# A change to a kernel

A Trainium2 kernel in raw Bass for eight cores. Each change is traced through the code before it is run; then its result is given, and at the end why.

## The inputs

From the reference program:

~~~python
D_MODEL = 1024
BATCH = 4
SEQ = 4096
DEPTH = 1
HEAD_DIM = 64
HEADS_PER_GROUP = D_MODEL // 128
ATT_GROUPS = ((128, 1), (512, 4), (2048, 16))
N_ATT_GROUPS = len(ATT_GROUPS)
N_ATT_HEADS = N_ATT_GROUPS * HEADS_PER_GROUP
ATT_WIDTH = N_ATT_HEADS * HEAD_DIM
ATT_OUT_WIDTH = HEADS_PER_GROUP * HEAD_DIM
ROT_DIM = HEAD_DIM // 4
ROPE_THETA = 500000.0
Q_BLOCK = 128
POOL_WINDOWS = (2, 4, 8, 16)
POOL_GROUPS = len(POOL_WINDOWS)
POOL_GROUP_WIDTH = D_MODEL // 8
POOL_WIDTH = POOL_GROUPS * POOL_GROUP_WIDTH
IN_WIDTH = 3 * ATT_WIDTH + POOL_WIDTH + 2 * D_MODEL
D_FF = -(-8 * D_MODEL // (3 * 256)) * 256
NORM_EPS = 1e-6
kernel_name = "hybrid_dilated_attn_pool_gated_block"
def setup_inputs(seed: int = 0) -> dict:
    key = jax.random.key(seed)
    ks = jax.random.split(key, 16)
    f32 = jnp.float32
    def dense(k, shape, fan_in):
        return jax.random.normal(k, shape, f32) * (fan_in ** -0.5)
    def gain(k, shape):
        return jnp.ones(shape, f32) + 0.02 * jax.random.normal(k, shape, f32)
    return {
        "x": jax.random.normal(ks[0], (BATCH, SEQ, D_MODEL), f32),
        "norm_mix": gain(ks[1], (DEPTH, D_MODEL)),
        "w_in": dense(ks[2], (DEPTH, D_MODEL, IN_WIDTH), D_MODEL),
        "w_pool_group": dense(ks[3], (DEPTH, POOL_GROUPS, POOL_GROUP_WIDTH, POOL_GROUP_WIDTH), POOL_GROUP_WIDTH),
        "pool_scale": gain(ks[4], (DEPTH, POOL_WIDTH)),
        "w_att_branch": dense(ks[5], (DEPTH, ATT_OUT_WIDTH, D_MODEL), ATT_OUT_WIDTH),
        "w_pool_branch": dense(ks[6], (DEPTH, POOL_WIDTH, D_MODEL), POOL_WIDTH),
        "w_out": dense(ks[7], (DEPTH, D_MODEL, D_MODEL), D_MODEL),
        "norm_ffn": gain(ks[8], (DEPTH, D_MODEL)),
        "w_ffn_gate": dense(ks[9], (DEPTH, D_MODEL, D_FF), D_MODEL),
        "w_ffn_up": dense(ks[10], (DEPTH, D_MODEL, D_FF), D_MODEL),
        "w_ffn_down": dense(ks[11], (DEPTH, D_FF, D_MODEL), D_FF),
        "norm_final": gain(ks[12], (D_MODEL,)),
    }
~~~

## The kernel

This version passes the check below. Parts that the changes do not touch are left out, as marked.

~~~python
import numpy as np
import concourse.bass as bass
import concourse.mybir as mybir
from concourse.bass_utils import run_bass_kernel_spmd
from contextlib import ExitStack
F32 = mybir.dt.float32
BF16 = mybir.dt.bfloat16
ALU = mybir.AluOpType
AF = mybir.ActivationFunctionType
D = 1024
S = 4096
NT = 2048
DFF = 2816
NJ = 22
EPS = 1e-6
# ... lines 16 to 25 stand in the diff
ACC = A0 + 14112
WP = A0 + 18208
PT = A0 + 21280
RP, RPS, RT1, RT2 = A0 + 22816, A0 + 23584, A0 + 24352, A0 + 24736
# ... lines 30 to 38 stand in the diff
class Tok:
    __slots__ = ("sem", "val")
    def __init__(self, sem, val):
        self.sem, self.val = sem, val
class DSem:
    def __init__(self, sem):
        self.sem, self.cnt = sem, 0
class Prog:
    ENGS = ("pe", "act", "dve", "pool", "sp")
    CE = ("pe", "act", "dve", "pool")
    def __init__(self, nc, es):
        self.nc, self.es = nc, es
        self.ops = {e: [] for e in self.ENGS}
        self.esem = {e: es.enter_context(nc.semaphore("es_" + e)) for e in self.CE}
        self.ecnt = {e: 0 for e in self.CE}
# ... lines 54 to 56 left out
    def dsem(self):
        self.nsem += 1
        return DSem(self.es.enter_context(self.nc.semaphore(f"ds{self.nsem}")))
    def _waits(self, eng, after):
        waits = []
        for t in after:
# ... lines 63 to 68 left out
            waits.append((t.sem, t.val))
        return waits
    def op(self, eng, fn, after=()):
        waits = self._waits(eng, after)
        self.ecnt[eng] += 1
        self.ops[eng].append((waits, fn, (self.esem[eng], 1)))
        return Tok(self.esem[eng], self.ecnt[eng])
    def dma(self, q, out, in_, ds, after=()):
        waits = self._waits(q, after)
        ds.cnt += 16
        self.ops[q].append((waits, lambda e: e.dma_start(out=out, in_=in_), (ds.sem, 16)))
        t = Tok(ds.sem, ds.cnt)
        self.dma_out.append(t)
        return t
    def wait(self, eng, after):
        waits = self._waits(eng, after)
        if waits:
            self.ops[eng].append((waits, None, None))
    def barrier(self):
        best = {}
        for t in self.dma_out:
            if id(t.sem) not in best or best[id(t.sem)].val < t.val:
                best[id(t.sem)] = t
        toks = [Tok(self.esem[e], self.ecnt[e]) for e in self.CE if self.ecnt[e] > 0] + list(best.values())
        self.dma_out = []
        for e in self.ENGS:
            self.wait(e, toks)
    def emit(self):
        with self.nc.Block() as block:
            for e, deco in (("pe", block.tensor), ("act", block.scalar), ("dve", block.vector),
                            ("pool", block.gpsimd), ("sp", block.sync)):
                ops = self.ops[e]
                def body(eng, ops=ops):
                    for waits, fn, inc in ops:
                        for s, v in waits:
                            eng.wait_ge(s, v)
                        if fn is not None:
                            ins = fn(eng)
                            if inc is not None:
                                ins.then_inc(inc[0], inc[1])
                deco(body)
# ... lines 110 to 126 left out
def build_program():
    nc = bass.Bass("TRN2", target_bir_lowering=False)
    dr = lambda n, s, k="ExternalInput": nc.dram_tensor(n, list(s), F32, kind=k).ap()
    T = dict(
        x=dr("x", [128, 8 * 4096]), w_in=dr("w_in", [128, 8 * 7168]), tab=dr("tab", [128, 7488]), cst=dr("cst", [128, 128]),
        msk=dr("msk", [128, 1024]), wpg=dr("wpg", [128, 512]), wab=dr("wab", [128, 4 * D]), wpb=dr("wpb", [128, 4 * D]),
        wout=dr("wout", [128, 8 * D]), wgu=dr("wgu", [128, 16 * DFF]), wd=dr("wd", [128, 8 * DFF]),
        oT=dr("oT", [D, NT], "ExternalOutput"),
        rin=nc.dram_tensor("rin", [2, 32 * 6144], BF16, kind="Internal").ap(),
        rout=nc.dram_tensor("rout", [2, 32 * 6144], BF16, kind="Internal").ap())
    with ExitStack() as es:
        P = Prog(nc, es)
# ... lines 139 to 141 left out
def _body(nc, es, P, T):
    x, w_in, tab, cst, msk, wpg, wab, wpb, wout, wgu, wd, oT, rin, rout = [
        T[k] for k in ("x", "w_in", "tab", "cst", "msk", "wpg", "wab", "wpb", "wout", "wgu", "wd", "oT", "rin", "rout")]
    nview = [0]
    def at(name, off, n, dt):
        return nc.alloc_sbuf_tensor_at(name, [128, n], dt, offset=BASE + 4 * off)[:, :]
    ps_s = es.enter_context(nc.psum_tensor("ps_s", [128, 1024], F32))
    ps_o = es.enter_context(nc.psum_tensor("ps_o", [128, 1024], F32))
    ps_p = es.enter_context(nc.psum_tensor("ps_p", [128, 2048], F32))
    PSB = [ps_s[:, 0:512], ps_s[:, 512:1024], ps_o[:, 0:512], ps_o[:, 512:1024]] + \
          [ps_p[:, 512 * i:512 * i + 512] for i in range(4)]
    def f32(name, off, n):
        nview[0] += 1
        return at(f"{name}{nview[0]}", off, n, F32)
    def bf(name, off, n):
        nview[0] += 1
        return at(f"{name}{nview[0]}", off, n, BF16)
    def mm(out, lhsT, rhs, start, stop, after=()):
        return P.op("pe", lambda e: e.matmul(out, lhsT=lhsT, rhs=rhs, start=start, stop=stop), after)
    def mmx(out, lhsT, rhs, start, stop, after=()):
        return P.op("pe", lambda e: e.matmul(out, lhsT=lhsT, rhs=rhs, start=start, stop=stop,
                                             skip_group_check=True), after)
    def act(out, in_, func, after=(), **kw):
        return P.op("act", lambda e: e.activation(out=out, in_=in_, func=func, **kw), after)
    def tt(out, in0, in1, op, after=()):
        return P.op("dve", lambda e: e.tensor_tensor(out=out, in0=in0, in1=in1, op=op), after)
    def stt(out, in0, scalar, in1, op0, op1, after=()):
        return P.op("dve", lambda e: e.scalar_tensor_tensor(out=out, in0=in0, scalar=scalar, in1=in1,
                                                            op0=op0, op1=op1), after)
    uth = at("uth", UT_H, 16384, BF16).rearrange("p (c t) -> p c t", c=8)
    uto = at("uto", UT_O, 16384, BF16).rearrange("p (c t) -> p c t", c=8)
    att = at("att", ATT, 8192, BF16).rearrange("p (c t) -> p c t", c=4)
    cstv = at("cst_s", CST, 128, F32)
    mskv = at("msk_s", MSK, 1024, BF16)
    onev = at("one_s", ONE, 128, BF16)
    tabv = at("tab_s", TABO, 7488, BF16)
    wpv = [at(f"wp{i}", o, 3072, BF16).rearrange("p (c n) -> p c n", c=8) for i, o in enumerate((WP, WP + 1536, WP2))]
    t_cst = P.dma("sp", cstv, cst, P.dsem())
    t_one = P.op("dve", lambda e: e.memset(onev, 1.0))
    def tile_of(w, o, c, n):
        return w[:, o:o + c * n].rearrange("p (c n) -> p c n", c=c)
    d_wp = [P.dsem() for _ in range(3)]
    d_tab = [P.dsem() for _ in range(3)]
    t_wp = [P.dma("pool", wpv[u], tile_of(w_in, 3072 * u, 8, 384), d_wp[u]) for u in range(2)]
    t_msk = P.dma("pool", mskv, msk, P.dsem())
    def load_tab(g, after):
        c = slice(TOFF[g], TOFF[g] + LQK[g] // 2)
        return P.dma("pool", tabv[:, c], tab[:, c], d_tab[g], after=after)
    bank_free = [None] * 4
    nbank = [0]
    def take_bank():
        k = nbank[0] % 4
        nbank[0] += 1
        return k, PSB[4 + k]
    xbuf = [at("xs0", ATT, 4096, F32), at("xs1", ACC, 4096, F32), at("xs2", QK_OFF[2], 4096, F32)]
    rsv = [at(f"rs{j}", NTMP + 512 * j, 512, F32) for j in range(2)]
    d_x = [P.dsem() for _ in PIECES]
    t_u = [None] * len(PIECES)
# ... lines 200 to 206 stand in the diff
    def squares(i):
        ts = []
        for c in range(8):
            o, p = u_of(i)[:, c, :], piece[i][:, c, :]
            ts.append(tt(o, p, p, ALU.mult, after=[t_ld[i]]) if i == 0 and c % 2 else
                      act(o, p, AF.Square, after=[t_ld[i]]))
        return ts
    def normalize(i, ts):
        n = PIECES[i][1]
        k, ps = take_bank()
        t = None
        for c in range(8):
            t = mm(ps[:, 0:n], onev, u_of(i)[:, c, :], c == 0, c == 7, after=[ts[c], t_one, bank_free[k]])
        r = rsv[i % 2][:, 0:n]
        t_ln = act(r, ps[:, 0:n], AF.Ln, after=[t, t_cst, t_u[i - 2] if i > 1 else None], scale=1.0 / D,
                   bias=cstv[:, 96:97])
        bank_free[k] = t_ln
        t = act(r, r, AF.Exp, after=[t_ln], scale=-0.5)
        for c in range(8):
            t_uc[i][c] = t_u[i] = stt(u_of(i)[:, c, :], piece[i][:, c, :], cstv[:, c:c + 1], r, ALU.mult, ALU.mult,
                                      after=[t])
    qk = [at(f"qk{g}", QK_OFF[g], LQK[g], BF16) for g in range(3)]
    vs = [at(f"v{g}", V_OFF[g], NBLK[g] * 192, BF16).rearrange("p (b k) -> p b k", k=192) for g in range(3)]
    acc = [at(f"acc{e}", ACC + 2048 * e, 2048, F32) for e in range(2)]
# ... lines 231 to 236 stand in the diff
        t_ones[g] = P.op("dve", lambda e: e.memset(vs[g][:, :, 64:128], 1.0), after)
    slot_free = [None] * 3
    t_v = [None] * 12
    t_rope = [None] * 12
    def qk_item(u, wcol, src, col, n, dst, d, i_src=None):
        def emit():
            k, ps = take_bank()
            t = None
            for c in range(8):
                t = mm(ps[:, 0:n], wpv[u % 3][:, c, wcol:wcol + 128], src[:, c, col:col + n], c == 0, c == 7,
                       after=[t_wp[u], bank_free[k], t_uc[i_src][c] if i_src is not None else None])
            bank_free[k] = act(dst, by_residue(ps[:, 0:n], d), AF.Copy, after=[t, slot_free[u % 3]])
        return emit
    def v_item(u, batch, i_src=None):
        g = u % 3
        d = GROUPS[g][1]
        def emit():
            k, ps = take_bank()
            t = None
            for i, (b, src, s0) in enumerate(batch):
                for c in range(8):
                    t = mm(ps[:, i * 128:(i + 1) * 128], src[:, c, s0:s0 + 127 * d + 1:d], wpv[u % 3][:, c, 256:384],
                           c == 0, c == 7, after=[t_wp[u], bank_free[k], t_uc[i_src][c] if i_src is not None else None])
            nb, b0 = len(batch), batch[0][0]
            by = batch[1][0] - b0 if nb > 1 else 1
            outv = vs[g][:, b0:b0 + by * (nb - 1) + 1:by, :].rearrange("p b (h k) -> p b h k", k=64)[:, :, 0:3:2, :]
            inv = ps[:, 0:nb * 128].rearrange("p (b h k) -> p b h k", b=nb, h=2)
            if u < 2:
                t_v[u] = bank_free[k] = P.op("dve", lambda e: e.tensor_copy(out=outv, in_=inv), [t, slot_free[g]])
            else:
                t_v[u] = bank_free[k] = act(outv, inv, AF.Copy, after=[t, slot_free[g]])
        return emit
    d_r = [P.dsem() for _ in range(4)]
    rope_free = [None]
    def rope_gather(u):
# ... lines 272 to 276 left out
        t_q = Tok(P.esem["act"], P.ecnt["act"])
        for e in range(2):
            t = P.dma("sp", rows[16 * e:16 * e + 16, :], qk[g][64 * e:64 * e + 16, :], d_r[0], after=[t_q])
        t2 = P.dma("sp", rp[:, 0:n // 4], fine, d_r[1], after=[t, rope_free[0]])
        for e in range(2):
            for h in range(2):
# ... lines 283 to 304 stand in the diff
        rope_free[0] = ts
    def v_blocks(g):
        d = GROUPS[g][1]
        blocks = []
        for b in range(16):
            r, qb = divmod(b, 16 // d)
            blocks.append((b, uto, r + 128 * d * qb))
        for r in range(d):
            blocks.append((16 + r, uth, 2048 - 128 * d + r))
        return blocks
    def own_item(u, typ, m, i_src=None):
        g = u % 3
        d = GROUPS[g][1]
        return qk_item(u, 128 * typ, uto, 512 * m, 512, own_dst(qk[g][:, 2048 * typ:2048 * typ + 2048], d, m), d, i_src)
# ... lines 319 to 333 left out
    s_free = [None]
    pt_free = [None] * 3
    o_free = [None, None]
    acc_t = [None, None]
    att_done = [None] * 4
    norm_q = []
    nstep = [0]
    pend = []
# ... lines 342 to 352 left out
    def scores(u, s):
# ... lines 354 to 357 left out
        for q, (b, pb) in enumerate(step_blocks(g, s)):
# ... lines 359 to 365 left out
        s_free[0] = t
        mk = mask_of(g, s)
        for e in range(2):
            pe_ = pts[i][:, 512 * e:512 * e + 512]
            t_m = tt(pe_, pe_, mk, ALU.mult, after=[t, t_msk])
        pend.append((u, s, i, t_m))
    def weighted(item):
        u, s, i, t_m = item
        g = u % 3
        sp = u // 3
        m = s // 2
        tl = None
        for q, (b, pb) in enumerate(step_blocks(g, s)):
            for e in range(2):
                c = 256 * (s % 2) + 128 * q
                o = ps_o[:, 512 * e + c:512 * e + c + 128]
                p0 = 512 * e + 256 * q
                mmx(o, vs[g][:, pb, 64 * e:64 * e + 128], pts[i][:, p0:p0 + 128], s % 2 == 0 and q == 0, False,
                    after=[t_m, t_v[u], t_ones[g], o_free[e]])
                tl = mmx(o, vs[g][:, b, 64 * e:64 * e + 128], pts[i][:, p0 + 128:p0 + 256], False,
                         s % 2 == 1 and q == 1)
        pt_free[i] = tl
        if s == 7:
            slot_free[g] = tl
        if s % 2 == 0:
            return
        for e in range(2):
            po = ps_o[:, 512 * e:512 * e + 512]
            av = chunk_view(acc[e], g, m)
            if g == 0:
                acc_t[e] = o_free[e] = act(av, po, AF.Copy, after=[tl, att_done[m]])
            else:
                acc_t[e] = o_free[e] = tt(av, chunk_cont(po, g), av, ALU.add, after=[tl, acc_t[e]])
        if u % 3 == 2 and m == 3:
            for c in range(4):
                norm_q.append((sp, c))
    def finish(sp, c):
        j = c % 2
        nt = ntm[j]
        cols = slice(512 * c, 512 * c + 512)
        den = [acc[0][64:128, cols], acc[1][0:64, cols]]
        t = None
        for e in range(2):
            t = act(nt[64 * e:64 * e + 64, :], den[e], AF.Ln, after=[acc_t[0], acc_t[1], nt_free[j]])
        t = act(nt, nt, AF.Exp, after=[t], scale=-1.0)
        for e in range(2):
            pr = slice(64 * e, 64 * e + 64)
            att_done[c] = tt(att[pr, sp, cols], acc[e][pr, cols], nt[pr, :], ALU.mult, after=[t])
        nt_free[j] = att_done[c]
    steps = [(u, s) for u in range(12) for s in range(8)]
# ... lines 416 to 422 stand in the diff
        if len(pend) > 2:
            weighted(pend.pop(0))
        if norm_q:
            finish(*norm_q.pop(0))
    def run(item, u_done=None):
        item()
# ... lines 429 to 436 stand in the diff
    def retire(u):
        while steps and steps[0][0] <= u:
            do_step()
        while pend and pend[0][0] <= u:
# ... lines 441 to 447 stand in the diff
    b0, b1, b2 = v_blocks(0), v_blocks(1), v_blocks(2)
    sq = [squares(0)]
    normalize(0, sq[0])
    t_ld.append(load_piece(3))
    sq.append(squares(1))
    for item in (halo_item(1, 0, 0), halo_item(0, 0, 0), v_item(1, b1[16:20], 0), v_item(0, b0[16:17], 0)):
        run(item)
# ... lines 455 to 467 stand in the diff
        m = i - 1
        todo = [own_item(0, 0, m, i), own_item(0, 1, m, i), own_item(1, 0, m, i), own_item(1, 1, m, i),
                v_item(0, b0[4 * m:4 * m + 4], i), v_item(1, b1[m:16:4], i)]
# ... lines 471 to 479 stand in the diff
    load_wp(4)
    far = [own_item(2, typ, m) for typ in range(2) for m in range(4)]
    far += [halo_item(2, 3), halo_item(2, 2, 5), halo_item(2, 1, 6), halo_item(2, 0, 7)]
    for k, item in enumerate(far):
        run(item, 2 if k == 11 else None)
        behind(k % 4, 5 + k // 4) if k < 8 else None
    att_done[:] = [t_u[7]] * 4
    for k in range(0, 32, 4):
        run(v_item(2, b2[k:k + 4]))
    load_wp(5)
    for u in range(3, 12):
        retire(u - 3)
        items, nqk = unit_items(u)
        for k, item in enumerate(items):
# ... lines 494 to 665 stand in the diff
            tg = 2 * pp + tl_
            return lambda c: ht[c][:, tg * 512:tg * 512 + 512]
        def fin(tl_, t_ex):
            tg = 2 * pp + tl_
            for c in range(8):
                st["t_ft"] = stt(ftv[:, c, tl_ * 512:tl_ * 512 + 512], ht[c][:, tg * 512:tg * 512 + 512],
                                 cstv[:, 8 + c:9 + c], rs2[tl_], ALU.mult, ALU.mult, after=[t_ex] + list(ft_after))
# ... lines 673 to 683 stand in the diff
        st = {}
        def src(tl_):
            tg = 2 * pp + tl_
            return lambda c: ht[c][:, tg * 512:tg * 512 + 512]
        def fin(tl_, t_ex):
            tg = 2 * pp + tl_
            cols = slice(tg * 512, tg * 512 + 512)
            for c in range(8):
                k = C["oi"] % 4
                C["oi"] += 1
                t_o = stt(ost[k], ht[c][:, cols], cstv[:, 16 + c:17 + c], rs2[tl_], ALU.mult, ALU.mult,
                          after=[t_ex, ostfree[k]])
                ostfree[k] = P.dma("sp", oT[c * 128:(c + 1) * 128, cols], ost[k], d_out[k], after=[t_o])
                out_toks.append(ostfree[k])
        def s0():
            st["ts"] = norm_a(src(0), all_toks())
        def s1():
            t_mm, t_ln, t_ex = norm_b(st["ts"], PSB[4], rs2[0])
# ... lines 702 to 704 left out
        def s2():
            t_mm, t_ln, t_ex = norm_b(st["ts"], PSB[5], rs2[1])
# ... lines 707 to 709 left out
    def c2(pp, t_ft, hooks):
        gufree = [[None, None], [None, None]]
        silfree = [None, None]
        it = 0
        for jb in range(11):
            if pp == 0 and jb == 0 and C.get("alt") is not None:
                wblk, t_w, i = C["alt"][0], C["alt"][1], None
            else:
# ... lines 718 to 720 left out
                t_w = P.dma("pool", wblk, tile_of(wgu, 4096 * jb, 8, 512), d_g[i], after=gfree[i])
# ... lines 722 to 740 left out
            if i is not None:
                gfree[i] = [Tok(P.esem["pe"], P.ecnt["pe"])]
            if jb in hooks:
                hooks[jb]()
    def c3(pp, hooks, stats=None):
        t_act = Tok(P.esem["dve"], P.ecnt["dve"])
# ... lines 747 to 753 left out
        it = 0
        for db in range(4):
            i = C["di"] % 2
            C["di"] += 1
            t_w = P.dma("pool", wdv[i], tile_of(wd, 5632 * db, NJ, 256), d_d[i], after=dfree[i])
            for dd in range(2):
                dc = 2 * db + dd
                for tl_ in range(2):
                    tg = 2 * pp + tl_
                    cols = slice(tg * 512, tg * 512 + 512)
# ... lines 764 to 767 left out
                    for j in range(NJ):
                        t = mm(PSB[4 + b][:], wdv[i][:, j, dd * 128:dd * 128 + 128], actt[:, j, lc], j == 0, j == NJ - 1,
                               after=[t_w, t_act, C["ofree2"][b]])
                    C["ofree2"][b] = tt(ht[dc][:, cols], PSB[4 + b][:], ht[dc][:, cols], ALU.add, after=[t])
                    if stats is not None:
                        k = stats["n"] % 8
                        stats["n"] += 1
                        t_sq = act(sq2[:, k, :], ht[dc][:, cols], AF.Square, after=[C["ofree2"][b], sq_free[k]])
                        spend.append((t_sq, k, tl_, dc))
                        if len(spend) > 2:
                            stat_mm()
            dfree[i] = [Tok(P.esem["pe"], P.ecnt["pe"])]
            if db in hooks:
# ... lines 781 to 792 stand in the diff
        for dc in range(8):
            b = it % 6
# ... lines 795 to 807 stand in the diff
    steps1[0]()
    c3(0, {0: steps1[1], 1: steps1[2]})
    steps4 = make_c4(0)
    steps4[0]()
    c2(1, st1["t_ft"], {0: steps4[1], 1: steps4[2]})
    t_pre = all_toks()
    fstats = dict(n=0, last=[None, None], pre=t_pre)
    P.wait("act", t_pre)
    c3(1, {}, stats=fstats)
    for tl_ in range(2):
        tg = 2 + tl_
        cols = slice(tg * 512, tg * 512 + 512)
        t_ln = act(rs2[tl_], PSB[tl_][:], AF.Ln, after=[fstats["last"][tl_], t_cst], scale=1.0 / D, bias=cstv[:, 96:97])
        t_ex = act(rs2[tl_], rs2[tl_], AF.Exp, after=[t_ln], scale=-0.5)
        for c in range(8):
            k16 = tl_ * 8 + c
# ... lines 824 to 830 stand in the diff
    best = {}
    for t_ in out_toks:
        if id(t_.sem) not in best or best[id(t_.sem)].val < t_.val:
            best[id(t_.sem)] = t_
    P.wait("sp", list(best.values()))
_NC_CACHE = {}
def _host_consts(hf):
    f32 = np.float32
    inv_freq = 500000.0 ** (-(np.arange(0, 16, 2, dtype=np.float64)) / 16.0)
    pos = np.concatenate([np.arange(2048) + (hf - 1) * 2048, np.arange(2048) + hf * 2048]).astype(np.float64)
    ang = pos[None, :] * inv_freq[:, None]
    cs, sn = np.cos(ang).astype(f32), np.sin(ang).astype(f32)
    tab = np.zeros((128, 7488), f32)
    for g, (_, d) in enumerate(GROUPS):
# ... lines 845 to 847 left out
        cols = np.concatenate([own, own, halo])
        n = len(cols) // 4
        for p in range(128):
            row, quarter = (p // 4) % 16, p % 4
            at = cols[quarter * n:quarter * n + n]
# ... lines 853 to 860 left out
def make_in_maps(x, norm_mix, w_in, w_pool_group, pool_scale, w_att_branch, w_pool_branch,
                 w_out, norm_ffn, w_ffn_gate, w_ffn_up, w_ffn_down, norm_final):
    f32 = np.float32
    x = np.asarray(x, f32)
    w_in0 = np.asarray(w_in, f32)[0]
    cols = []
    for sp in range(4):
        for g in range(3):
            for typ in range(3):
                base = typ * 1536 + g * 512 + sp * 128
                cols.append(np.arange(base, base + 128))
    def tiled(w, cols, n):
        k = w.shape[0] // 128
# ... lines 874 to 880 stand in the diff
    wgu = tiled(np.stack([wg, wu], axis=2).reshape(D, 2 * DFF), np.arange(2 * DFF), 512)
    wd = tiled(np.asarray(w_ffn_down, f32)[0], np.arange(D), 256)
    wpg = np.ascontiguousarray(np.asarray(w_pool_group, f32)[0].transpose(1, 0, 2).reshape(128, 512))
    wab = tiled(np.asarray(w_att_branch, f32)[0], np.arange(D), 128)
    wpb = tiled(np.asarray(w_pool_branch, f32)[0], np.arange(D), 128)
    wout = tiled(np.asarray(w_out, f32)[0], np.arange(D), 128)
    in_maps = []
    for c in range(8):
        b, hf = c // 2, c % 2
        xT = np.zeros((D, 4096), f32)
# ... lines 891 to 902 left out
        for gz in range(4):
# ... lines 904 to 923 left out
~~~

## The check

Each version is built for the chip and then run in the instruction-level simulator with its race detector on. The run must end, and the outputs must be finite and agree with the reference within bounds. A version can fail by a data race, a semaphore race, a deadlock, NaN or inf, wrong values, a read of memory that it has not written, or a refusal by the build. The simulator fills memory that was never written with NaN and refuses most reads of bytes that still belong to an earlier tile.

## Change 1, to the kernel above

~~~diff
--- before.py
+++ after.py
@@ -16,10 +16,8 @@
 GROUPS = ((128, 1), (512, 4), (2048, 16))
 NBLK = (17, 20, 32)
 BASE = 16512
-NW = 52512
 UT_H, UT_O, ATT = 0, 8192, 16384
 CST, MSK, ONE = 20480, 20608, 21120
-R = 21504
 A0 = 21248
 QK_OFF = (A0, A0 + 3744, A0 + 7968)
 V_OFF = (A0 + 2112, A0 + 6048, A0 + 11040)
@@ -30,9 +28,17 @@
 TABO = A0 + 25120
 NTMP = A0 + 28864
 WP2 = A0 + 29888
-POOLT, MERGED, TMPB = 29696, 33792, 41984
+RTD = A0 + 31424
+POOLT = (A0, A0 + 1024, A0 + 2048, WP2)
+MERGED, HT4, HT5 = A0 + 3744, A0 + 11936, A0 + 18208
+SIG, M12, RING = ACC, ACC + 2048, TABO
+WO = (A0 + 3072, A0 + 24352, A0 + 28192, A0 + 28704, A0 + 29216, A0 + 30912, A0 + 31424, MSK)
 ACTT, RS2 = 8192, 19456
-FT, WGU, WD, SQ2, SIL, OST = 29696, 33792, 39936, 46080, 48128, 49152
+FT, SQ2 = ACC, A0
+WGU = (RING, A0 + 3744, A0 + 5792)
+WD = (A0 + 7840, A0 + 28192)
+SIL = A0 + 10656
+OST = (A0 + 27168, A0 + 27680, A0 + 2048, A0 + 2560)
 LQK = (4224, 4608, 6144)
 TOFF = (0, 2112, 4416)
 PIECES = ((1536, 512), (2048, 512), (2560, 512), (3072, 512), (3584, 512), (1024, 512), (512, 512), (0, 512))
@@ -200,7 +206,7 @@
     t_uc = [[None] * 8 for _ in PIECES]
     piece = [xbuf[i % 3].rearrange("p (c t) -> p c t", c=8) for i in range(8)]
     def load_piece(i):
-        return P.dma("sp", piece[i], tile_of(x, 4096 * i, 8, 512), d_x[i], after=[t_u[i - 3]] if i > 2 else [])
+        return P.dma("sp" if i < 5 else "pool", piece[i], tile_of(x, 4096 * i, 8, 512), d_x[i], after=[t_u[i - 3]] if i > 2 else [])
     def u_of(i):
         t0, n = PIECES[i]
         return uth[:, :, t0:t0 + n] if t0 < 2048 else uto[:, :, t0 - 2048:t0 - 2048 + n]
@@ -231,6 +237,9 @@
     pts = [at(f"pt{i}", PT + 512 * i, 1024, BF16) for i in range(3)]
     rp, rps = at("rp", RP, 1536, BF16), at("rps", RPS, 1536, BF16)
     rt1, rt2 = at("rt1", RT1, 384, F32), at("rt2", RT2, 384, F32)
+    rtd = {0: (at("rtd0", RTD, 264, F32), at("rtd1", RTD + 264, 264, F32)),
+           11: (at("rtd2", TABO, 384, F32), at("rtd3", TABO + 384, 384, F32))}
+    rtd_free = [[]]
     ntm = [at(f"ntm{i}", NTMP + 512 * i, 512, F32) for i in range(2)]
     t_ones = [None] * 3
     def ones_of(g, after=()):
@@ -283,22 +292,26 @@
                 o, i = 64 * e + 32 * h, 64 * e + 32 - 32 * h
                 t2 = P.dma("sp", rps[o:o + 32, 0:n // 4], fine[i:i + 32, :], d_r[1])
         return t2
-    def gtt(out, in0, in1, op, after):
-        return P.op("pool", lambda e: e.tensor_tensor(out=out, in0=in0, in1=in1, op=op), after)
     def rope_turn(u, t_in):
         g = u % 3
         n = LQK[g]
         h = n // 16
-        t = None
+        both = u in (0, 11)
+        t = dict(pool=None, dve=None)
         for j in range(4):
+            en = "dve" if both and j > 1 else "pool"
+            a, b = (rt1, rt2) if en == "pool" else rtd[u]
+            def op(out, in0, in1, f, after):
+                return P.op(en, lambda e: e.tensor_tensor(out=out, in0=in0, in1=in1, op=f), after)
             c = slice(j * h, j * h + h)
             tc = tabv[:, TOFF[g] + j * h:TOFF[g] + j * h + h]
             tsn = tabv[:, TOFF[g] + n // 4 + j * h:TOFF[g] + n // 4 + j * h + h]
-            t1 = gtt(rt1[:, 0:h], rp[:, c], tc, ALU.mult, [t_in, t_tab[g], t])
-            t2 = gtt(rt2[:, 0:h], rps[:, c], tsn, ALU.mult, [t])
-            t = gtt(rp[:, c], rt1[:, 0:h], rt2[:, 0:h], ALU.add, [t1, t2])
+            t1 = op(a[:, 0:h], rp[:, c], tc, ALU.mult, [t_in, t_tab[g], t[en]] + rtd_free[0])
+            t2 = op(b[:, 0:h], rps[:, c], tsn, ALU.mult, [t[en]])
+            t[en] = op(rp[:, c], a[:, 0:h], b[:, 0:h], ALU.add, [t1, t2])
+        rtd_free[0] = [t["pool"]] if u == 10 else []
         s = rout[u % 2, 0:32 * n]
-        ts = P.dma("pool", s.rearrange("(p x) -> p x", x=n // 4), rp[:, 0:n // 4], d_r[2], after=[t])
+        ts = P.dma("pool", s.rearrange("(p x) -> p x", x=n // 4), rp[:, 0:n // 4], d_r[2], after=[t["pool"], t["dve"]])
         rows = s.rearrange("(q x) -> q x", x=n)
         for e in range(2):
             t_rope[u] = P.dma("pool", qk[g][64 * e:64 * e + 16, :], rows[16 * e:16 * e + 16, :], d_r[3], after=[ts])
@@ -416,7 +429,8 @@
     ready = [None] * 12
     n_item = [0]
     credit = [0.0]
-    RATE = 0.66
+    RATE = [0.66]
+    LAG = 15
     def do_step():
         u, s = steps.pop(0)
         scores(u, s)
@@ -429,8 +443,8 @@
         n_item[0] += 1
         if u_done is not None:
             rope_turn(u_done, rope_gather(u_done))
-            ready[u_done] = n_item[0] + 11
-        credit[0] = min(credit[0] + RATE, 1.5)
+            ready[u_done] = n_item[0] + LAG
+        credit[0] = min(credit[0] + RATE[0], 1.5)
         if credit[0] >= 1.0 and steps and ready[steps[0][0]] is not None and ready[steps[0][0]] <= n_item[0]:
             credit[0] -= 1.0
             do_step()
@@ -441,7 +455,9 @@
             weighted(pend.pop(0))
     def load_wp(u, after=None):
         t_wp.append(P.dma("pool", wpv[u % 3], tile_of(w_in, 3072 * u, 8, 384), d_wp[u % 3],
-                          after=[Tok(P.esem["pe"], P.ecnt["pe"])] if after is None else after))
+                          after=[Tok(P.esem["pe"], P.ecnt["pe"]), t_rope[u - 2], t_rope[u - 1]] if after is None else after))
+    zw = [at(f"zw{gz}", WP + 512 * gz, 1024, BF16).rearrange("p (c n) -> p c n", c=8) for gz in range(4)]
+    wpgv = at("wpgs", WP + 2048, 512, BF16)
     ones_of(0)
     ones_of(1)
     t_ld = [load_piece(i) for i in range(3)]
@@ -455,13 +471,14 @@
     normalize(1, sq[1])
     t_ld.append(load_piece(4))
     load_wp(2, [t_ld[3]])
-    t_tab = [load_tab(0, [t_ld[4]])]
+    t_tab = []
     sq.append(squares(2))
     def behind(k, i):
         if k == 1:
             normalize(i + 1, sq[i + 1])
             if i + 4 < 8:
                 t_ld.append(load_piece(i + 4))
+                t_tab.append(load_tab(i - 1, [t_ld[i + 3]]))
         if k == 3 and i + 2 < 8:
             sq.append(squares(i + 2))
     for i in range(1, 5):
@@ -471,9 +488,6 @@
         for k, item in enumerate(todo):
             run(item, {1: 0, 3: 1}.get(k) if i == 4 else None)
             behind(k, i)
-        if i == 2:
-            t_tab.append(load_tab(1, [t_ld[5]]))
-            t_tab.append(load_tab(2, [t_ld[6]]))
     slot_free[2] = t_u[5]
     ones_of(2, [t_u[5]])
     load_wp(3)
@@ -494,172 +508,189 @@
             run(item, u if k == nqk - 1 else None)
         if u + 3 < 12:
             load_wp(u + 3)
-    zw = at("zw", WP, 4096, BF16).rearrange("p (c n) -> p c n", c=8)
-    wpgv = at("wpgs", WP + 2048, 512, BF16)
-    d_b = P.dsem()
-    t_pe = Tok(P.esem["pe"], P.ecnt["pe"])
-    P.dma("pool", zw, tile_of(w_in, 36864, 8, 512), d_b, after=[t_pe])
-    t_zw = t_wpg = P.dma("pool", wpgv, wpg, d_b)
-    while steps:
-        do_step()
-    while pend:
-        weighted(pend.pop(0))
-    while norm_q:
-        finish(*norm_q.pop(0))
-    P.barrier()
-    ht = [f32("ht_", UT_H + c * 2048, 2048) if c < 4 else f32("ht_", R + (c - 4) * 2048, 2048) for c in range(8)]
-    d_h = P.dsem()
-    x_own = x[:, 4096:20480].rearrange("p (m c t) -> p m c t", m=4, c=8)
-    t_h = [None] * 8
-    for c in range(4, 8):
-        t_h[c] = P.dma("sp", ht[c].rearrange("p (m t) -> p m t", m=4), x_own[:, :, c, :], d_h)
-    poolt = bf("poolt_", POOLT, 4 * 2048).rearrange("p (c t) -> p c t", c=4)
-    merged = bf("merged_", MERGED, 8 * 2048).rearrange("p (c t) -> p c t", c=8)
-    pre = [bf("pre_", WP + 2304 + i * 256, 512) for i in range(4)]
-    o = WP + 3328
-    zbuf = [[f32("zbuf_", o + (2 * i + k) * 528, 528) for k in range(2)] for i in range(4)]; o += 4224
-    ta, tb = f32("ta_", o, 528), f32("ta_", o + 528, 528); o += 1056
-    t16 = f32("t16_", o, 16); o += 16
-    assert o <= NW
-    halo_tok = [None] * 4
-    psz_free = [None] * 4
+        if u == 9:
+            t_pe = Tok(P.esem["pe"], P.ecnt["pe"])
+            t_zw = [P.dma("pool", zw[gz], tile_of(w_in, 36864 + 1024 * gz, 8, 128), P.dsem(), after=[t_pe])
+                    for gz in range(3)]
+        if u == 10:
+            t_pe = Tok(P.esem["pe"], P.ecnt["pe"])
+            t_zw.append(P.dma("pool", zw[3], tile_of(w_in, 36864 + 3072, 8, 128), P.dsem(), after=[t_pe]))
+            t_wpg = P.dma("pool", wpgv, wpg, P.dsem())
+    zbuf = [[f32("zbuf_", (2 * i + k) * 528, 528) for k in range(2)] for i in range(4)]
+    tab2 = {"dve": [f32("ta_", 4224 + 528 * i, 528) for i in range(2)],
+            "pool": [f32("tp_", 5280 + 528 * i, 528) for i in range(2)]}
+    t16 = f32("t16_", 6336, 16)
+    pre = [bf("pre_", 6352 + i * 256, 512) for i in range(4)]
+    poolt = [bf("poolt_", POOLT[gz], 2048) for gz in range(4)]
+    t_it = Tok(P.esem["pe"], P.ecnt["pe"])
+    kh, psh = take_bank()
     for gz in range(4):
-        t = None
         for c in range(8):
-            t = mm(PSB[gz][:, 0:16], zw[:, c, gz * 128:(gz + 1) * 128], uth[:, c, 2032:2048], c == 0, c == 7,
-                   after=[t_zw])
-        halo_tok[gz] = act(zbuf[gz][0][:, 0:16], PSB[gz][:, 0:16], AF.Copy, after=[t])
-        psz_free[gz] = halo_tok[gz]
-    t_halo = Tok(P.esem["pe"], P.ecnt["pe"])
-    for c in range(4):
-        t_h[c] = P.dma("sp", ht[c].rearrange("p (m t) -> p m t", m=4), x_own[:, :, c, :], d_h, after=[t_halo])
-    t_h = [t_h[3]] * 8
+            t_halo = mm(psh[:, 16 * gz:16 * gz + 16], zw[gz][:, c, :], uth[:, c, 2032:2048], c == 0, c == 7,
+                        after=[t_zw[gz], bank_free[kh]])
+    halo_tok = [act(zbuf[gz][0][:, 0:16], psh[:, 16 * gz:16 * gz + 16], AF.Copy, after=[t_halo]) for gz in range(4)]
+    bank_free[kh] = halo_tok[3]
     pre_free = [None] * 4
-    ppfree = [None] * 4
     zb_free = [[None, None] for _ in range(4)]
+    tab_last = dict(dve=None, pool=None)
     b1_pend = []
-    tab_last = [None]
-    def b1_pool(item):
-        gz, cols, t_p = item
-        psp = PSB[4 + gz]
-        t_m = mm(psp[:], wpgv[:, gz * 128:(gz + 1) * 128], pre[gz], True, True,
-                 after=[t_p, t_wpg, ppfree[gz]])
-        pre_free[gz] = t_m
-        ppfree[gz] = act(poolt[:, gz, cols], psp[:], AF.Copy, after=[t_m], scale=cstv[:, 24 + gz:25 + gz])
-    for tg in range(4):
-        cols = slice(tg * 512, tg * 512 + 512)
-        kb = tg % 2
-        for gz in range(4):
-            psz = PSB[gz]
-            z = zbuf[gz][kb]
-            zn = zbuf[gz][1 - kb]
+    t_pl = [None]
+    def z_item(tg, gz):
+        def emit():
+            cols = slice(tg * 512, tg * 512 + 512)
+            kb = tg % 2
+            z, zn = zbuf[gz][kb], zbuf[gz][1 - kb]
+            k, psz = take_bank()
             t = None
             for c in range(8):
-                t = mm(psz[:], zw[:, c, gz * 128:(gz + 1) * 128], uto[:, c, cols], c == 0, c == 7,
-                       after=[t_zw, psz_free[gz]])
+                t = mm(psz[:], zw[gz][:, c, :], uto[:, c, cols], c == 0, c == 7, after=[bank_free[k]])
             t_z = act(z[:, 16:528], psz[:], AF.Copy, after=[t, zb_free[gz][kb]])
-            psz_free[gz] = t_z
+            bank_free[k] = t_z
             t_hn = act(zn[:, 0:16], z[:, 512:528], AF.Copy, after=[t_z, zb_free[gz][1 - kb]])
-            w = 2 ** (gz + 1)
-            cur, lo, t_c = z, 0, t_z
-            bufs = [ta, tb]
-            sh = 1
+            en = "pool" if gz > 1 else "dve"
+            cur, lo, sh, t_c = z, 0, 1, t_z
             for lvl in range(gz + 1):
-                nxt = bufs[lvl % 2]
-                nlo = lo + sh
-                t_c = tt(nxt[:, nlo:528], cur[:, nlo:528], cur[:, nlo - sh:528 - sh], ALU.add,
-                         after=[t_c, halo_tok[gz], pre_free[gz], tab_last[0]] if lvl == 0 else [t_c])
+                nxt, nlo = tab2[en][lvl % 2], lo + sh
+                o, a, b = nxt[:, nlo:528], cur[:, nlo:528], cur[:, nlo - sh:528 - sh]
+                t_c = P.op(en, lambda e, o=o, a=a, b=b: e.tensor_tensor(out=o, in0=a, in1=b, op=ALU.add),
+                           [t_c, halo_tok[gz], tab_last[en]])
                 cur, lo = nxt, nlo
                 sh *= 2
-            t_p = stt(pre[gz], cur[:, 16:528], 1.0 / w, z[:, 16:528], ALU.mult, ALU.subtract,
+            t_p = stt(pre[gz], cur[:, 16:528], 1.0 / 2 ** (gz + 1), z[:, 16:528], ALU.mult, ALU.subtract,
                       after=[t_c, pre_free[gz]])
             if tg == 0:
                 t_f = tt(t16, cur[:, 16:32], cstv[:, 28 + gz * 16:28 + gz * 16 + 16], ALU.mult, after=[t_p])
                 t_p = tt(pre[gz][:, 0:16], t16, z[:, 16:32], ALU.subtract, after=[t_f])
             zb_free[gz][kb] = t_p
-            tab_last[0] = t_p
+            tab_last[en] = t_p
             halo_tok[gz] = t_hn
             b1_pend.append((gz, cols, t_p))
-            if len(b1_pend) > 2:
-                b1_pool(b1_pend.pop(0))
-    while b1_pend:
-        b1_pool(b1_pend.pop(0))
-    P.barrier()
-    o = TMPB
+            if len(b1_pend) > 4:
+                pool_mm()
+        return emit
+    def pool_mm():
+        gz, cols, t_p = b1_pend.pop(0)
+        k, psp = take_bank()
+        pre_free[gz] = mm(psp[:], wpgv[:, gz * 128:(gz + 1) * 128], pre[gz], True, True,
+                          after=[t_p, t_wpg, bank_free[k]])
+        t_pl[0] = bank_free[k] = act(poolt[gz][:, cols], psp[:], AF.Copy, after=[pre_free[gz], t_it, slot_free[0]],
+                                     scale=cstv[:, 24 + gz:25 + gz])
+    merged = bf("merged_", MERGED, 8 * 2048).rearrange("p (c t) -> p c t", c=8)
     ring = []
     for i in range(2):
-        ga = bf("ga_", o, 1024).rearrange("p (c n) -> p c n", c=8); o += 512
-        gp = bf("gp_", o, 1024).rearrange("p (c n) -> p c n", c=8); o += 512
-        ab = bf("ab_", o, 512).rearrange("p (c n) -> p c n", c=4); o += 256
-        pb = bf("pb_", o, 512).rearrange("p (c n) -> p c n", c=4); o += 256
-        ring.append((ga, gp, ab, pb))
-    sig = [[f32("sig_", o + (2 * i + k) * 512, 512) for k in range(2)] for i in range(2)]; o += 2048
-    m12 = [[f32("m12_", o + (2 * i + k) * 512, 512) for k in range(2)] for i in range(2)]; o += 2048
-    d_r = [P.dsem(), P.dsem()]
-    rfree = [[], []]
+        o = RING + 1536 * i
+        ring.append((bf("ga_", o, 1024).rearrange("p (c n) -> p c n", c=8),
+                     bf("gp_", o + 512, 1024).rearrange("p (c n) -> p c n", c=8),
+                     bf("ab_", o + 1024, 512).rearrange("p (c n) -> p c n", c=4),
+                     bf("pb_", o + 1280, 512).rearrange("p (c n) -> p c n", c=4)))
+    sig = [[f32("sig_", SIG + (2 * i + k) * 512, 512) for k in range(2)] for i in range(2)]
+    m12 = [[f32("m12_", M12 + (2 * i + k) * 512, 512) for k in range(2)] for i in range(2)]
+    d_rg = [P.dsem(), P.dsem()]
+    t_ring = [None] * 8
+    def load_ring(dc, after):
+        i = dc % 2
+        ga, gp, ab, pb = ring[i]
+        P.dma("pool", ga, tile_of(w_in, 40960 + 2048 * dc, 8, 128), d_rg[i], after=after)
+        P.dma("pool", gp, tile_of(w_in, 40960 + 2048 * dc + 1024, 8, 128), d_rg[i])
+        P.dma("pool", ab, tile_of(wab, 512 * dc, 4, 128), d_rg[i])
+        t_ring[dc] = P.dma("pool", pb, tile_of(wpb, 512 * dc, 4, 128), d_rg[i])
+    t_rp = [Tok(P.esem["pool"], P.ecnt["pool"]), t_rope[11], Tok(P.esem["dve"], P.ecnt["dve"])]
+    load_ring(0, t_rp)
+    load_ring(1, t_rp)
+    RATE[0] = 0.95
+    for tg in range(4):
+        for gz in range(4):
+            run(z_item(tg, gz))
+    while steps:
+        do_step()
+        if b1_pend:
+            pool_mm()
+    while pend:
+        weighted(pend.pop(0))
+        if b1_pend:
+            pool_mm()
+    while b1_pend:
+        pool_mm()
+    while norm_q:
+        finish(*norm_q.pop(0))
+    def all_toks():
+        return [Tok(P.esem[e], P.ecnt[e]) for e in P.CE]
+    t_b1 = all_toks()
+    P.wait("sp", t_b1)
+    ht = [f32("ht_", (UT_H + c * 2048) if c < 4 else HT4 if c == 4 else HT5 + 2048 * (c - 5), 2048) for c in range(8)]
+    d_h = P.dsem()
+    x_own = x[:, 4096:20480].rearrange("p (m c t) -> p m c t", m=4, c=8)
+    t_h = [P.dma("sp", ht[c].rearrange("p (m t) -> p m t", m=4), x_own[:, :, c, :], d_h) for c in range(8)][7]
+    wo = [bf("wo_", WO[i], 1024).rearrange("p (c n) -> p c n", c=8) for i in range(8)]
+    P.wait("pool", t_b1)
+    t_wo = [P.dma("pool", wo[dc], tile_of(wout, 1024 * dc, 8, 128), P.dsem()) for dc in range(8)]
     sgfree = [None, None]
     mfree = [None, None]
-    pfree = [[None] * 4, [None] * 4]
-    it = 0
-    for dc in range(8):
-        i = dc % 2
-        ga, gp, ab, pb = ring[i]
-        P.dma("pool", ga, tile_of(w_in, 40960 + 2048 * dc, 8, 128), d_r[i], after=rfree[i])
-        P.dma("pool", gp, tile_of(w_in, 40960 + 2048 * dc + 1024, 8, 128), d_r[i])
-        P.dma("pool", ab, tile_of(wab, 512 * dc, 4, 128), d_r[i])
-        t_w = P.dma("pool", pb, tile_of(wpb, 512 * dc, 4, 128), d_r[i])
-        for tg in range(4):
-            cols = slice(tg * 512, tg * 512 + 512)
-            s = it % 2
-            it += 1
-            bA, bP, bYA, bYP = [PSB[4 * s + k] for k in range(4)]
-            tA = tP = tYA = tYP = None
-            for c in range(8):
-                tA = mm(bA[:], ga[:, c, :], uto[:, c, cols], c == 0, c == 7, after=[t_w, pfree[s][0]])
-            for c in range(8):
-                tP = mm(bP[:], gp[:, c, :], uto[:, c, cols], c == 0, c == 7, after=[pfree[s][1]])
-            for c in range(4):
-                tYA = mm(bYA[:], ab[:, c, :], att[:, c, cols], c == 0, c == 3, after=[pfree[s][2]])
-            for c in range(4):
-                tYP = mm(bYP[:], pb[:, c, :], poolt[:, c, cols], c == 0, c == 3, after=[pfree[s][3]])
-            t_sa = act(sig[s][0], bA[:], AF.Sigmoid, after=[tA, sgfree[s]])
-            t_sp = act(sig[s][1], bP[:], AF.Sigmoid, after=[tP, sgfree[s]])
-            pfree[s][0], pfree[s][1] = t_sa, t_sp
-            t_m1 = tt(m12[s][0], bYA[:], sig[s][0], ALU.mult, after=[tYA, t_sa, mfree[s]])
-            t_m2 = tt(m12[s][1], bYP[:], sig[s][1], ALU.mult, after=[tYP, t_sp, mfree[s]])
-            pfree[s][2], pfree[s][3] = t_m1, t_m2
-            sgfree[s] = t_m2
-            t_mg = tt(merged[:, dc, cols], m12[s][0], m12[s][1], ALU.add, after=[t_m1, t_m2])
-            mfree[s] = t_mg
-        rfree[i] = [Tok(P.esem["pe"], P.ecnt["pe"])]
-    P.barrier()
+    pfree = [[s_free[0], s_free[0], o_free[0], o_free[1]], list(bank_free)]
+    t_mg = {}
+    iters = [(dc, tg) for dc in range(8) for tg in range(4)]
+    def gates(it):
+        dc, tg = iters[it]
+        s = it % 2
+        ga, gp = ring[dc % 2][0:2]
+        cols = slice(tg * 512, tg * 512 + 512)
+        bA, bP = PSB[4 * s], PSB[4 * s + 1]
+        tA = tP = None
+        for c in range(8):
+            tA = mm(bA[:], ga[:, c, :], uto[:, c, cols], c == 0, c == 7, after=[t_ring[dc], pfree[s][0]])
+        for c in range(8):
+            tP = mm(bP[:], gp[:, c, :], uto[:, c, cols], c == 0, c == 7, after=[pfree[s][1]])
+        pfree[s][0] = act(sig[s][0], bA[:], AF.Sigmoid, after=[tA, sgfree[s], att_done[3]])
+        pfree[s][1] = act(sig[s][1], bP[:], AF.Sigmoid, after=[tP])
+    def branches(it):
+        dc, tg = iters[it]
+        s = it % 2
+        ab, pb = ring[dc % 2][2:4]
+        cols = slice(tg * 512, tg * 512 + 512)
+        bYA, bYP = PSB[4 * s + 2], PSB[4 * s + 3]
+        tYA = tYP = None
+        for c in range(4):
+            tYA = mm(bYA[:], ab[:, c, :], att[:, c, cols], c == 0, c == 3, after=[pfree[s][2], att_done[tg]])
+        for c in range(4):
+            tYP = mm(bYP[:], pb[:, c, :], poolt[c][:, cols], c == 0, c == 3, after=[pfree[s][3], t_pl[0]])
+        t_m1 = tt(m12[s][0], bYA[:], sig[s][0], ALU.mult, after=[tYA, pfree[s][0], mfree[s]])
+        t_m2 = tt(m12[s][1], bYP[:], sig[s][1], ALU.mult, after=[tYP, pfree[s][1]])
+        pfree[s][2], pfree[s][3] = t_m1, t_m2
+        sgfree[s] = t_m2
+        t_mg[tg] = mfree[s] = tt(merged[:, dc, cols], m12[s][0], m12[s][1], ALU.add, after=[t_m1, t_m2])
+    gates(0)
+    for it in range(32):
+        if it + 1 < 32:
+            gates(it + 1)
+        branches(it)
+        if it % 4 == 3 and it // 4 + 2 < 8:
+            load_ring(it // 4 + 2, [Tok(P.esem["pe"], P.ecnt["pe"])])
+    t_b2pe = Tok(P.esem["pe"], P.ecnt["pe"])
     actt = bf("actt_", ACTT, NJ * 1024).rearrange("p (j t) -> p j t", j=NJ)
     rs2 = [f32("rs2_", RS2, 512), f32("rs2_", RS2 + 512, 512)]
     ftv = bf("ftv_", FT, 8 * 1024).rearrange("p (c t) -> p c t", c=8)
-    wguv = [bf("wguv_", WGU + i * 2048, 4096).rearrange("p (c n) -> p c n", c=8) for i in range(3)]
-    wdv = [bf("wdv_", WD + i * 2816, 5632).rearrange("p (j n) -> p j n", j=NJ) for i in range(2)]
+    wguv = [bf("wguv_", o, 4096).rearrange("p (c n) -> p c n", c=8) for o in WGU]
+    wdv = [bf("wdv_", o, 5632).rearrange("p (j n) -> p j n", j=NJ) for o in WD]
     sq2 = bf("sq2_", SQ2, 4096).rearrange("p (c t) -> p c t", c=8)
     sil = [f32("sil_", SIL + i * 512, 512) for i in range(2)]
-    ost = [f32("ost_", OST + i * 512, 512) for i in range(4)]
+    ost = [f32("ost_", o, 512) for o in OST]
     d_g = [P.dsem() for _ in range(3)]
     d_d = [P.dsem() for _ in range(2)]
     d_out = [P.dsem() for _ in range(4)]
-    gfree = [[], [], []]
+    gfree = [[t_b2pe], [], []]
     dfree = [[], []]
     ostfree = [None] * 4
     out_toks = []
     C = dict(gi=0, di=0, oi=0, ofree2=[None] * 4)
     def norm_a(src_fn, after):
         return [act(sq2[:, c, :], src_fn(c), AF.Square, after=after) for c in range(8)]
-    def norm_b(ts, psb, rsv):
+    def norm_b(ts, psb, rsv, free=None):
         t = None
         for c in range(8):
-            t = mm(psb[:], onev, sq2[:, c, :], c == 0, c == 7, after=[ts[c], t_one])
+            t = mm(psb[:], onev, sq2[:, c, :], c == 0, c == 7, after=[ts[c], t_one, free])
         t_ln = act(rsv, psb[:], AF.Ln, after=[t, t_cst], scale=1.0 / D, bias=cstv[:, 96:97])
         t_ex = act(rsv, rsv, AF.Exp, after=[t_ln], scale=-0.5)
         return t, t_ln, t_ex
-    def all_toks():
-        return [Tok(P.esem[e], P.ecnt[e]) for e in ("pe", "act", "dve")]
     def make_c1(pp, first_after, ft_after):
         st = {}
         def src(tl_):
@@ -673,11 +704,11 @@
         def s0():
             st["ts"] = norm_a(src(0), first_after() if callable(first_after) else first_after)
         def s1():
-            t_mm, t_ln, t_ex = norm_b(st["ts"], PSB[0], rs2[0])
+            t_mm, t_ln, t_ex = norm_b(st["ts"], PSB[0], rs2[0], C.get("free01"))
             fin(0, t_ex)
             st["ts"] = norm_a(src(1), [t_mm, Tok(P.esem["dve"], P.ecnt["dve"])])
         def s2():
-            t_mm, t_ln, t_ex = norm_b(st["ts"], PSB[1], rs2[1])
+            t_mm, t_ln, t_ex = norm_b(st["ts"], PSB[1], rs2[1], C.get("free01"))
             fin(1, t_ex)
         return [s0, s1, s2], st
     def make_c4(pp):
@@ -781,12 +812,11 @@
                 hooks[db]()
         while spend:
             stat_mm()
-    wo = [bf("wo_", TMPB + i * 512, 1024).rearrange("p (c n) -> p c n", c=8) for i in range(8)]
-    t_wo = [P.dma("pool", wo[dc], tile_of(wout, 1024 * dc, 8, 128), P.dsem()) for dc in range(8)]
     wgu_alt = bf("wgu_alt_", ACTT + 18 * 512, 4096).rearrange("p (c n) -> p c n", c=8)
-    C["alt"] = (wgu_alt, P.dma("pool", wgu_alt, tile_of(wgu, 0, 8, 512), P.dsem()))
+    C["alt"] = (wgu_alt, P.dma("pool", wgu_alt, tile_of(wgu, 0, 8, 512), P.dsem(), after=[t_b2pe]))
+    C["free01"] = pfree[0][1]
     steps, st0 = make_c1(0, all_toks, [])
-    bfree = [None] * 6
+    bfree = pfree[0][2:4] + pfree[1]
     it = 0
     for tg in range(4):
         cols = slice(tg * 512, tg * 512 + 512)
@@ -795,13 +825,12 @@
             it += 1
             t = None
             for c in range(8):
-                t = mm(PSB[2 + b][:], wo[dc][:, c, :], merged[:, c, cols], c == 0, c == 7, after=[t_wo[dc], bfree[b]])
-            bfree[b] = tt(ht[dc][:, cols], PSB[2 + b][:], ht[dc][:, cols], ALU.add, after=[t, t_h[dc]])
+                t = mm(PSB[2 + b][:], wo[dc][:, c, :], merged[:, c, cols], c == 0, c == 7, after=[t_wo[dc], bfree[b], t_mg[tg]])
+            bfree[b] = tt(ht[dc][:, cols], PSB[2 + b][:], ht[dc][:, cols], ALU.add, after=[t, t_h])
         if tg < 3:
             steps[tg]()
     t_b3pe = Tok(P.esem["pe"], P.ecnt["pe"])
-    for i_ in range(3):
-        gfree[i_] = [t_b3pe]
+    gfree[1] = gfree[2] = [t_b3pe]
     c2(0, Tok(P.esem["dve"], P.ecnt["dve"]), {})
     t_c2pe = Tok(P.esem["pe"], P.ecnt["pe"])
     steps1, st1 = make_c1(1, all_toks(), [t_c2pe])
@@ -824,7 +853,7 @@
             if k16 < 4:
                 slot, dsem_, pre_ = ost[k16], d_out[k16], [ostfree[k16]]
             else:
-                slot, dsem_, pre_ = f32("ost_", WGU + (k16 - 4) * 512, 512), d_out[k16 % 4], []
+                slot, dsem_, pre_ = f32("ost_", WGU[(k16 - 4) // 4] + (k16 % 4) * 512, 512), d_out[k16 % 4], []
             t_o = stt(slot, ht[c][:, cols], cstv[:, 16 + c:17 + c], rs2[tl_], ALU.mult, ALU.mult,
                       after=[t_ex] + pre_)
             out_toks.append(P.dma("sp", oT[c * 128:(c + 1) * 128, cols], slot, dsem_, after=[t_o]))
@@ -874,7 +903,7 @@
         t = w[:, cols].reshape(k, 128, len(cols) // n, n).transpose(1, 2, 0, 3)
         return np.ascontiguousarray(t.reshape(128, -1))
     gate_cols = np.concatenate([np.arange(o + 128 * dc, o + 128 * dc + 128) for dc in range(8) for o in (5120, 6144)])
-    w_in_r = np.concatenate([tiled(w_in0, np.concatenate(cols), 384), tiled(w_in0, np.arange(4608, 5120), 512),
+    w_in_r = np.concatenate([tiled(w_in0, np.concatenate(cols), 384), tiled(w_in0, np.arange(4608, 5120), 128),
                              tiled(w_in0, gate_cols, 128)], axis=1)
     wg = np.asarray(w_ffn_gate, f32)[0].reshape(D, NJ, 128)
     wu = np.asarray(w_ffn_up, f32)[0].reshape(D, NJ, 128)
~~~

### Trace

1. The hunks in order:
 - The map constants change: RTD, POOLT list, MERGED, HT4/HT5, SIG, M12, RING, WO, FT, SQ2, WGU, WD, SIL, OST; NW, R and TMPB go.
 - `load_piece` puts pieces 5 to 7 on the pool queue.
 - New `rtd` scratch and `rtd_free`; `rope_turn` splits j=2,3 onto DVE for u=0 and 11.
 - RATE becomes a list and LAG is 15.
 - `load_wp` gains `t_rope` waits; `zw` and `wpgv` become views in the WP slots.
 - Table loads move into `behind`.
 - `zw`/`wpg` loads move into the unit loop at u=9 and u=10.
 - The pooling phase becomes `z_item`/`pool_mm`, on banks PSB[4..7], with zbuf, tab2, t16 and pre in the old `uth`, and no barrier.
 - The gate phase becomes `gates`/`branches` with `load_ring`.
 - The barriers are replaced by tokens; `wo`, `wguv`, `C["free01"]` and `bfree` are rewired.
 - The last output slots and the host tiling of the pool weights (128 columns) change.

2. Space. The highest view is `rtd1`: RTD+264+264 = A0+31952 = 53200 words. 16512+4·53200 = 229312 bytes, against 224 KiB = 229376. It fits, ending 64 bytes below that. The last `WO` at A0+31424 ends at A0+31936, lower. `WO[7]` = MSK covers words 20608 to 21120, exactly up to ONE.

3. Pieces and tables. At i=1, `behind(1, 1)` runs `normalize(2)`, then `load_piece(5)` waits on t_u[2], then `load_tab(0, [t_ld[4]])`. t_ld holds 0 to 5 at that point. i=2 and i=3 give tables 1 and 2 with t_ld[5] and t_ld[6]. The first `rope_turn(0)` runs at i=4, so `t_tab[0]` exists. Every token refers to an operation already created, so no cycle across queues can form.

4. Rope on DVE. For u=0, h = 4224/16 = 264, which fits `rtd0`. For u=11, h = 384, and `rtd2`/`rtd3` cover TABO to TABO+768 words, inside table 0 (1056 words). Table 0 is last read by u=9 on pool. `rtd_free[0] = [t["pool"]] if u == 10` gives a later pool count, and u=11's first DVE op waits on it. The store waits on both `t["pool"]` and `t["dve"]`. This closes.

5. `zw` loads. At u=9 the three pieces go to WP..WP+1536, which is slot 0, used by unit 9. `t_pe` is taken after its items. At u=10, `zw[3]` and `wpgv` go to WP+1536..WP+2304, in slot 1, again behind `t_pe`. Each has its own semaphore. The host tiling of 128 columns matches the 1024-element stride. This closes.

6. Do the pooling buffers overwrite `uth` while PE reads it? The four halo groups read `uth[:, c, 2032:2048]`. The act copies are built after the loop with the final `t_halo`, so they follow every such matmul. The later `z[:, 16:528]` writes wait on newer PE tokens. The Trainium skill's TensorE page says MATMULs complete in program order, so this closes. The last word is 6352+1024 = 7376, below 8192.

7. The shift adds. gz 2 and 3 use pool tensor_tensor on SBUF fp32, which is legal. Each level waits on `t_c`, and level 0 waits on `tab_last[en]`, the DVE token that ended the previous use of the pair. `zb_free[gz][kb] = t_p` follows the pool reads through `t_c`. This closes.

8. `pre[gz]`, one buffer per gz, four in all. The writer is `stt(pre[gz], ..., after=[t_c, pre_free[gz]])`. The reader is the matmul in `pool_mm`, which sets `pre_free[gz]`. While the sixteen items are built, the queue drains only by `if len(b1_pend) > 4`. Items numbered n = 4·tg+gz:
 - n=0: append, length 1, nothing popped; pre[0] holds tg 0.
 - n=1, 2, 3: lengths 2, 3, 4, nothing popped. `pre_free` is still [None]*4.
 - n=4 (tg 1, gz 0): the DVE `stt` into pre[0] is created with `pre_free[0]` = None. Only then does the append make length 5, and `pool_mm` pops item 0.
 - That matmul reads pre[0] with waits `t_p` of item 0, `t_wpg` and `bank_free[k]`.

9. Does something else pop item 0 earlier? `run` calls the item and perhaps `do_step`, which calls `scores`, `weighted` and `finish`; none of these calls `pool_mm`. The drain loops come after all sixteen items. So item 0 is unread when item 4's writer is created.

10. Does an indirect chain order the two? The `stt` of item 4 waits on `t_c`, which comes from `t_z` of item 4, and that comes from item 4's eight projection matmuls. The item 0 matmul stands on PE after those eight, so reaching `t_z` says nothing about it. In the other direction, the matmul waits on DVE only up to item 0's `t_p`, an older count than item 4's `stt`; its bank wait is an act token of a prior user. Neither precedes the other. The DVE write of pre[0] and the PE read of pre[0] are unordered.

11. Middle and last trips. n=8 writes pre[0] with `pre_free[0]` from item 0's matmul, while item 4 is still queued, so the same pair recurs. n=15 writes pre[3] with item 11 still queued. All twelve writers from n=4 on have this gap. The earlier threshold of 2 left at most two items queued, so the same-gz matmul already stood in `pre_free`.

12. Remaining places. `load_ring` puts four DMAs on one semaphore and waits only on the fourth. Its reuse waits on PE, which had waited on the full 64. `d_h` is waited on only at its last value. `pfree` starts from `s_free`, `o_free` and `bank_free`, covering all eight banks. `bfree = pfree[0][2:4] + pfree[1]` covers banks 2 to 7, and `free01` covers banks 0 and 1 through act order.

13. Weighing. Steps 8 to 11 leave an unordered write and read of the same SBUF bytes on every schedule. In time the matmul may read first and give right numbers, or the write may win and give finite wrong ones; the race detector should report the pair either way. The forecast is a data race on `pre[0]` at item 4.

Verdict before the run: it fails with a data race (chance of passing: 4 in 100).

### Result

The version failed with a data race.

~~~text
RaceCondition: Single-core race (core 0)
WRITE(pre_14_97) without proper synchronization with prior op READ(pre_14_97) which is PE instruction #4697, but this WRITE is only synchronized with PE instructions through #4696.
Prior Instruction I-5301 :  PE Matmult out=[dt.float32@ps_p_set+1024:[[2048, 128], [1, 512]]] in=[dt.bfloat16@pre_14_97_set:[[512, 128], [1, 512]], dt.bfloat16@wpgs_83_set:[[512, 128], [1, 128]]] start_tensor_calc=True stop_tensor_calc=True tile_size=(128, 128) tile_position=(0, 0)  update:S[es_pe]++1
Current Instruction I-11299 : DVE TensorScalarPtr out=[dt.bfloat16@pre_14_97_set:[[512, 128], [1, 512]]] in=[dt.float32@ta_9_92_set+16:[[528, 128], [1, 512]], 0.5, dt.float32@zbuf_2_85_set+16:[[528, 128], [1, 512]]] op0=AluOpType.mult reverse0=False op1=AluOpType.subtract reverse1=False apply_transpose=False is_tensor_scalar_addr=False is_scalar_tensor_tensor=True is_tensor_tensor_scan=False negate_second_output=False  update:S[es_dve]++1
~~~

## Trying a fix

Steps 8 to 10 found this fault. `pre_14_97` is `pre[0]`: the DVE write with factor 0.5 is item 4's `stt`, synchronized through PE #4696, the last projection matmul, while item 0's `wpgv` matmul is PE #4697. A repair must build that reader before the next writer for every gz.

~~~diff
--- before.py
+++ after.py
@@ -566,5 +566,5 @@
             halo_tok[gz] = t_hn
             b1_pend.append((gz, cols, t_p))
-            if len(b1_pend) > 4:
+            if len(b1_pend) > 3:
                 pool_mm()
         return emit
~~~

Item n now pops item n-3 after its append, so item n+1 finds `pre_free[gz]` set by the reader of item n-3, four items back. Three items stay queued. The first copy into `poolt` comes one item earlier, by which point unit 9 should have set `slot_free[0]`: unit 11 likely has 20 items, about 13 steps at 0.66. The remaining risk is a fault in the gate or output phases, whose orders and space otherwise appear to close. Chance of passing: 84 in 100.

The patched version passed the check.

The run confirms that draining one item earlier removes the race; the patched version was not run on a chip. The patch cures the fault: each reader is built, and its token stored, before the next write of its buffer. It gives up one item of queue depth, three left waiting instead of four. The unit 11 item count and the step count in the forecast rest on left-out lines; the pass does not test them alone.

## Why change 1 failed

A token orders only operations up to its own count, and a free token protects only writers built after it is stored; both follow from `Tok` and `op` in the code. Before the change, the threshold of 2 built each reader before the next writer of its buffer.

The overview page of the Trainium skill calls unsynchronised access a real hazard. A chip likely reads first here, but nothing guarantees it (not run).

The trace in hindsight. The forecast of a data race was right. Step 8 decided it, and step 10 excluded the indirect chain. Recounted: queue lengths 2, 3, 4 and then 5, and twelve writers from n=4 to n=15. Space is 53200 words, 229312 bytes, 64 below 229376. Step 9 rests partly on left-out lines of `scores`. The patched version keeps everything in steps 2 to 7 and 12, so the check objects to none of it there. No second fault showed once the first was gone.

To carry over. When a change deepens a deferred queue whose items read one buffer per group, check that the reader of each buffer is emitted, and its free token stored, before the next writer of that buffer is built, or that another wait of the writer covers the reader. Count the queue length at the writer, not after the append.
